# A change to a kernel

A Trainium2 kernel in Tile for eight cores. Each change is traced through the code before it is run; then its result is given, and at the end why.

## The reference

~~~python
import math
import jax, jax.numpy as jnp
from jax import lax
import numpy as np
D_MODEL = 1024
BATCH = 1
SEQ = 1024
DEPTH = 2
N_A = max(1, DEPTH // 2)
N_B = DEPTH - N_A
D_CONV = D_MODEL
CONV_K = 3
N_HEADS = 16
HEAD_DIM = D_MODEL // N_HEADS
D_ATTN = N_HEADS * HEAD_DIM
Q_BLOCK = 128
EPS = 1e-6
kernel_name = "yoco_shortconv_stickbreaking_adaln"
def rmsnorm(x, g):
    xf = x.astype(jnp.float32)
    y = xf * lax.rsqrt(jnp.mean(xf * xf, axis=-1, keepdims=True) + EPS)
    return (y * g.astype(jnp.float32)).astype(x.dtype)
def modulation(c, w, b, n):
    m = jax.nn.silu(c) @ w + b
    return jnp.split(m, n, axis=-1)
def modulated_norm(x, g, shift, scale):
    return rmsnorm(x, g) * (1.0 + scale[:, None, :]) + shift[:, None, :]
def causal_dwconv(u, w):
    return lax.conv_general_dilated(
        u, w[:, None, :].astype(u.dtype), window_strides=(1,),
        padding=[(CONV_K - 1, 0)], dimension_numbers=("NWC", "WIO", "NWC"),
        feature_group_count=u.shape[-1])
def short_conv_layer(x, c, mod_w, mod_b, norm_g, w_in, conv_w, w_out):
    shift, scale, gate = modulation(c, mod_w, mod_b, 3)
    h = modulated_norm(x, norm_g, shift, scale)
    proj = h @ w_in
    b_gate, c_gate, u, z = jnp.split(proj, 4, axis=-1)
    y = b_gate * causal_dwconv(c_gate * u, conv_w)
    y = y * jax.nn.silu(z)
    return x + gate[:, None, :] * (y @ w_out)
def stick_breaking_attention(q, k, v):
    seq = q.shape[2]
    inv_sqrt_d = 1.0 / math.sqrt(q.shape[-1])
    outs = []
    for i in range(seq // Q_BLOCK):
        q0 = i * Q_BLOCK
        kend = q0 + Q_BLOCK
        qb = q[:, :, q0:kend].astype(jnp.float32)
        kb = k[:, :, :kend].astype(jnp.float32)
        vb = v[:, :, :kend]
        z = jnp.einsum('bhqd,bhkd->bhqk', qb, kb) * inv_sqrt_d
        qpos = q0 + jnp.arange(Q_BLOCK)[:, None]
        kpos = jnp.arange(kend)[None, :]
        mask = kpos < qpos
        log_beta = jax.nn.log_sigmoid(z)
        log_1m_beta = jnp.where(mask, log_beta - z, 0.0)
        suffix = lax.cumsum(log_1m_beta, axis=3, reverse=True) - log_1m_beta
        a = jnp.where(mask, jnp.exp(log_beta + suffix), 0.0)
        outs.append(jnp.einsum('bhqk,bhkd->bhqd', a.astype(vb.dtype), vb))
    return jnp.concatenate(outs, axis=2)
def split_heads(t):
    b, s, _ = t.shape
    return t.reshape(b, s, N_HEADS, HEAD_DIM).transpose(0, 2, 1, 3)
def stick_breaking_layer(x, c, k, v, mod_w, mod_b, norm_g, w_qz, w_out):
    shift, scale, gate = modulation(c, mod_w, mod_b, 3)
    h = modulated_norm(x, norm_g, shift, scale)
    proj = h @ w_qz
    q, z = jnp.split(proj, 2, axis=-1)
    o = stick_breaking_attention(split_heads(q), k, v)
    b, _, s, _ = o.shape
    o = o.transpose(0, 2, 1, 3).reshape(b, s, D_ATTN)
    o = o * jax.nn.silu(z)
    return x + gate[:, None, :] * (o @ w_out)
def setup_float32(seed: int = 0) -> dict:
    key = jax.random.key(0)
    ks = jax.random.split(key, 20)
    D = D_MODEL
    nrm = lambda k, shape, s: jax.random.normal(k, shape, jnp.float32) * s
    return {
        "x": nrm(ks[0], (BATCH, SEQ, D), 1.0),
        "c": nrm(ks[1], (BATCH, D), 1.0),
        "a_mod_w": nrm(ks[2], (N_A, D, 3 * D), 0.02),
        "a_mod_b": nrm(ks[3], (N_A, 3 * D), 0.01),
        "a_norm_g": 1.0 + nrm(ks[4], (N_A, D), 0.02),
        "a_w_in": nrm(ks[5], (N_A, D, 4 * D_CONV), D ** -0.5),
        "a_conv_w": nrm(ks[6], (N_A, CONV_K, D_CONV), CONV_K ** -0.5),
        "a_w_out": nrm(ks[7], (N_A, D_CONV, D), D_CONV ** -0.5),
        "kv_mod_w": nrm(ks[8], (D, 2 * D), 0.02),
        "kv_mod_b": nrm(ks[9], (2 * D,), 0.01),
        "kv_norm_g": 1.0 + nrm(ks[10], (D,), 0.02),
        "w_kv": nrm(ks[11], (D, 2 * D_ATTN), D ** -0.5),
        "b_mod_w": nrm(ks[12], (N_B, D, 3 * D), 0.02),
        "b_mod_b": nrm(ks[13], (N_B, 3 * D), 0.01),
        "b_norm_g": 1.0 + nrm(ks[14], (N_B, D), 0.02),
        "b_w_qz": nrm(ks[15], (N_B, D, 2 * D_ATTN), D ** -0.5),
        "b_w_out": nrm(ks[16], (N_B, D_ATTN, D), D_ATTN ** -0.5),
        "final_norm_g": 1.0 + nrm(ks[17], (D,), 0.02),
    }
def reference_float32(x, c, a_mod_w, a_mod_b, a_norm_g, a_w_in, a_conv_w, a_w_out,
              kv_mod_w, kv_mod_b, kv_norm_g, w_kv,
              b_mod_w, b_mod_b, b_norm_g, b_w_qz, b_w_out, final_norm_g):
    k = v = None
    for layer in range(DEPTH):
        if layer < N_A:
            x = short_conv_layer(x, c, a_mod_w[layer], a_mod_b[layer], a_norm_g[layer],
                                 a_w_in[layer], a_conv_w[layer], a_w_out[layer])
        else:
            if layer == N_A:
                kv_shift, kv_scale = modulation(c, kv_mod_w, kv_mod_b, 2)
                hkv = modulated_norm(x, kv_norm_g, kv_shift, kv_scale)
                k_flat, v_flat = jnp.split(hkv @ w_kv, 2, axis=-1)
                k, v = split_heads(k_flat), split_heads(v_flat)
            j = layer - N_A
            x = stick_breaking_layer(x, c, k, v, b_mod_w[j], b_mod_b[j], b_norm_g[j],
                                     b_w_qz[j], b_w_out[j])
    return rmsnorm(x, final_norm_g)
_drawn_inputs = setup_float32
def setup_float32(seed=0):
    import zlib
    import numpy as np
    out = dict(_drawn_inputs(seed))
    spreads = {}
    factors = {'a_mod_b': 3.91,
     'a_norm_g': 3.72,
     'kv_mod_b': 8.0,
     'kv_norm_g': 8.0,
     'b_mod_b': 8.0,
     'b_norm_g': 8.0,
     'final_norm_g': 2.885}
    for name, (base, spread) in spreads.items():
        noise = np.random.default_rng([zlib.crc32(name.encode()), seed]).standard_normal(out[name].shape)
        drawn = base * np.exp(spread * noise) if base else spread * noise
        out[name] = __import__('jax').numpy.asarray(drawn.astype(out[name].dtype))
    for name, factor in factors.items():
        out[name] = (out[name] * factor).astype(out[name].dtype)
    return out
def setup_inputs():
    return {k: jnp.asarray(v).astype(jnp.bfloat16) for k, v in setup_float32(0).items()}
def reference(**inputs):
    out = reference_float32(**{k: v.astype(jnp.float32) for k, v in inputs.items()})
    return jax.tree.map(lambda v: v.astype(jnp.bfloat16), out)
~~~

## The kernel

This version passes the check below.

~~~python
from concourse import mybir, bass
AF = mybir.ActivationFunctionType
OP = mybir.AluOpType
AX = mybir.AxisListType
bf = mybir.dt.bfloat16
f16 = mybir.dt.float16
f32 = mybir.dt.float32
RG = [list(range(8))]
EPS = 1e-6
def input_shard_spec():
    ax = ("core_a", "core_b", "hbm")
    return {
        "a_mod_w": (None, None, ax),
        "a_mod_b": (None, ax),
        "kv_mod_w": (None, ax),
        "kv_mod_b": (ax,),
        "b_mod_w": (None, None, ax),
        "b_mod_b": (None, ax),
    }
def kernel(tc, ins, outs):
    nc = tc.nc
    ins = {k: t[tuple(slice(None) for _ in t.shape)] for k, t in ins.items()}
    PS = bass.MemoryType.PSUM
    with (
        tc.tile_pool(name="sb", bufs=1) as sb,
        tc.tile_pool(name="wk", bufs=2) as wk,
        tc.tile_pool(name="pbig", bufs=2, space=PS) as pbig,
        tc.tile_pool(name="pt", bufs=2, space=PS) as pt,
        tc.tile_pool(name="pm", bufs=1, space=PS) as pmm,
        tc.manual_schedule(),
    ):
        x = ins["x"][0]
        out = outs[0][0]
        queue = []
        def bulk(dst, src, depth=4):
            d = nc.sync.dma_start(out=dst, in_=src)
            if len(queue) >= depth:
                tc.add_manual_dep(
                    d.ins, queue[-depth].ins.name,
                    mybir.DependencyInfo(mybir.DependencyClass.Sync, mybir.DependencyReason.DATA),
                    reason="bounds the transfers in flight",
                )
            queue.append(d)
            return d
        def load_after(dst, src, after):
            d = nc.sync.dma_start(out=dst, in_=src)
            tc.add_manual_dep(
                d.ins, after.ins.name,
                mybir.DependencyInfo(mybir.DependencyClass.Sync, mybir.DependencyReason.DATA),
                reason="keeps the exchange first",
            )
        def rows8(ap):
            return ap.rearrange("(a b) -> a b", b=128)
        def kxn(ap):
            return ap.rearrange("(a p) c -> p a c", p=128)
        warm0 = sb.tile([1, 1], f32, name="warm0")
        nc.vector.memset(warm0[:], 0.0)
        idle = sb.tile([128, 512], bf, name="idle")
        nc.vector.memset(idle[:], 0.0)
        vid = nc.vector.partition_id()
        nc.scalar.activation(warm0[:], warm0[:], AF.Silu)
        vecs = sb.tile([16, 128], bf, name="vecs")
        vecs2 = sb.tile([16, 128], bf, name="vecs2")
        nc.scalar.dma_start(out=vecs[0:8, :], in_=rows8(ins["c"][0]))
        bmoda = sb.tile([1, 384], bf, name="bmoda")
        nc.scalar.dma_start(out=bmoda[:], in_=ins["a_mod_b"])
        nc.scalar.dma_start(out=vecs[8:16, :], in_=rows8(ins["a_norm_g"][0]))
        wam = sb.tile([128, 8, 384], bf, name="wam", tag="s6")
        amw = kxn(ins["a_mod_w"][0])
        for k0, k1 in ((0, 3), (3, 6), (6, 8)):
            bulk(wam[:, k0:k1], amw[:, k0:k1])
        pid = nc.sync.partition_id()
        hh = (pid >> 2).with_bounds(min_val=0, max_val=1)
        g4 = (pid & 3).with_bounds(min_val=0, max_val=3)
        xtt = sb.tile([128, 4, 1024], bf, name="xtt", tag="s8x")
        xh = sb.tile([4, 1024], bf, name="xh")
        def load_x(s, j):
            bulk(xtt[:, 2 * s + j, :], x[bass.ds(hh * 256 + (512 * s + 128 * j), 128), :])
        wins = [sb.tile([128, 8, 2, 256], bf, name=f"win{i}", tag=("s8a", "s8b")[i]) for i in range(2)]
        winv = ins["a_w_in"][0].rearrange("(a p) (g c) -> p a g c", p=128, g=4)
        def load_win(i, j):
            src = (2, 1, 3, 0)[2 * i + j]
            for k0 in (0, 4):
                bulk(wins[i][:, k0:k0 + 4, j], winv[:, k0:k0 + 4, src, bass.ds(g4 * 256, 256)])
        load_x(0, 0)
        load_x(0, 1)
        load_win(0, 0)
        load_win(0, 1)
        load_x(1, 0)
        load_x(1, 1)
        nc.sync.dma_start(out=xh[0:2, :], in_=x[bass.ds(hh * 254, 2), :])
        nc.sync.dma_start(out=xh[2:4, :], in_=x[bass.ds(hh * 256 + 510, 2), :])
        cwr = sb.tile([3, 256], bf, name="cwr")
        nc.sync.dma_start(out=cwr[:], in_=ins["a_conv_w"][0][:, bass.ds(g4 * 256, 256)])
        load_win(1, 0)
        load_win(1, 1)
        wkm = sb.tile([128, 8, 640], bf, name="wkm")
        kmw = kxn(ins["kv_mod_w"])
        bmw = kxn(ins["b_mod_w"][0])
        xo = sb.tile([128, 1024], bf, name="xo")
        for s in range(4):
            nc.sync.dma_start(out=xo[32 * s:32 * s + 32, :], in_=x[bass.ds(pid * 32 + 256 * s, 32), :])
        wao = sb.tile([128, 8, 1024], bf, name="wao", tag="s16")
        aow = kxn(ins["a_w_out"][0])
        def load_wao(o0, o1):
            for o in range(o0, o1):
                for k0 in (0, 4):
                    bulk(wao[:, k0:k0 + 4, o * 256:(o + 1) * 256], aow[:, k0:k0 + 4, o * 256:(o + 1) * 256], 3 if o > 1 else 4)
        load_wao(0, 2)
        for k0 in (0, 4):
            bulk(wkm[:, k0:k0 + 4, 0:256], kmw[:, k0:k0 + 4], 3)
        for k0, k1 in ((0, 3), (3, 6), (6, 8)):
            bulk(wkm[:, k0:k1, 256:640], bmw[:, k0:k1], 3)
        load_wao(2, 4)
        wp = sb.tile([128, 8, 4, 128], bf, name="wp")
        wqv = ins["b_w_qz"][0].rearrange("(a p) (g c) -> p a g c", p=128, g=2)
        wkv = ins["w_kv"].rearrange("(a p) (g c) -> p a g c", p=128, g=2)
        def wp_source(g, k0):
            v = wqv[:, :, g] if g < 2 else wkv[:, :, g - 2]
            return v[:, k0:k0 + 4, bass.ds(pid * 128, 128)]
        for g in (2, 0):
            for k0 in (0, 4):
                bulk(wp[:, k0:k0 + 4, g], wp_source(g, k0), 2)
        wbo = sb.tile([128, 8, 1024], bf, name="wbo")
        gfin = sb.tile([128, 256], bf, name="gfin")
        for c in range(4):
            nc.sync.dma_start(
                out=gfin[c * 32:(c + 1) * 32, :],
                in_=ins["final_norm_g"][c * 256:(c + 1) * 256].unsqueeze(0).broadcast_to([32, 256]),
            )
        ident = sb.tile([128, 128], bf, name="ident")
        nc.gpsimd.memset(ident[:], 0.0)
        nc.gpsimd.affine_select(
            out=ident[:], in_=ident[:], compare_op=OP.not_equal, fill=1.0, base=0,
            pattern=[[-1, 128]], channel_multiplier=1,
        )
        identh = sb.tile([128, 128], f16, name="identh")
        nc.gpsimd.tensor_copy(identh[:], ident[:])
        negh = sb.tile([128, 128], f16, name="negh")
        nc.gpsimd.tensor_scalar(negh[:], ident[:], -1.0, None, op0=OP.mult)
        floor = sb.tile([128, 1024], bf, name="floor")
        nc.gpsimd.memset(floor[:], 0.0)
        nc.gpsimd.affine_select(
            out=floor[:, 896:1024], in_=floor[:, 896:1024], compare_op=OP.is_ge, fill=1.0, base=-1,
            pattern=[[-1, 128]], channel_multiplier=1,
        )
        mhalf = sb.tile([128, 1], f32, name="mhalf")
        nc.gpsimd.memset(mhalf[:], -0.5)
        ones = sb.tile([128, 128], f32, name="ones")
        nc.gpsimd.memset(ones[:], 1.0)
        onesq = sb.tile([128, 128], bf, name="onesq")
        nc.gpsimd.memset(onesq[:], 1.0)
        onesb = sb.tile([128, 2], bf, name="onesb")
        nc.gpsimd.memset(onesb[:, 0:1], 1.0)
        nc.gpsimd.memset(onesb[:, 1:2], 0.0)
        quad = sb.tile([128, 4, 32], f32, name="quad")
        nc.gpsimd.tensor_tensor(quad[:, 0], ident[:, 0:32], ident[:, 32:64], OP.add)
        nc.gpsimd.tensor_tensor(quad[:, 1], ident[:, 64:96], ident[:, 96:128], OP.add)
        nc.gpsimd.tensor_tensor(quad[:, 0], quad[:, 0], quad[:, 1], OP.add)
        for c in range(1, 4):
            nc.gpsimd.tensor_copy(quad[:, c], quad[:, 0])
        def keep_warm(n):
            ps = pmm.tile([128, 512], f32, name="mm")
            for _ in range(n):
                nc.tensor.matmul(ps[:], ident[:], idle[:], start=True, stop=True)
        flags = sb.tile([128, 8], f32, name="flags")
        nc.gpsimd.memset(flags[:, 0:4], 0.0)
        nc.gpsimd.memset(flags[:, 4:8], 1.0)
        def rstd_of(ssq, n, name):
            ms = wk.tile([n, 1], f32, name=f"ms{name}")
            nc.vector.tensor_scalar(ms[:], ssq, 1.0 / 1024, EPS, op0=OP.mult, op1=OP.add)
            r = wk.tile([n, 1], f32, name=f"r{name}")
            nc.gpsimd.tensor_tensor(r[:], ms[:], mhalf[0:n, :], OP.pow)
            return r
        def hilo(src, shape, name):
            hl = sb.tile([*shape, 2], bf, name=name)
            nc.vector.tensor_copy(hl[..., 0], src)
            nc.vector.tensor_tensor(hl[..., 1], src, hl[..., 0], OP.subtract)
            return hl
        def interleave(*gens):
            gens = list(gens)
            while gens:
                gens = [g for g in gens if next(g, g) is not g]
        def opened(dsts):
            cm = tc.collective(replica_groups=RG, shared_outs=dsts, sems=len(dsts))
            cc = cm.__enter__()
            left = [len(dsts)]
            def sender(k):
                def send(src, **pattern):
                    inc = cc.remote_dma_broadcast_einops(dsts[k], src, remote_sem=cc.sems[k], **pattern)
                    cc.wait_inc(cc.sems[k], inc, acquire=[dsts[k]])
                    left[0] -= 1
                    if not left[0]:
                        cm.__exit__(None, None, None)
                return send
            return [sender(k) for k in range(len(dsts))]
        yrs = [sb.tile([128, 8, 2, 32], bf, name=f"yr{h}") for h in range(2)]
        xall = [sb.tile([128, 8, 8, 64], bf, name=f"xall{h}") for h in range(2)]
        modall = [sb.tile([128, 8, n], f32, name=f"modall{n}") for n in (3, 5)]
        send_mod1, send_mod2, send_y0, send_y1, send_x0, send_x1 = opened(
            [t[:] for t in modall] + [t[:].rearrange("p r c t -> p r (c t)") for t in yrs]
            + [t[:].rearrange("p r k t -> p r (k t)") for t in xall]
        )
        GATHER = dict(repeat="R p f -> S p R f")
        SCATTER = dict(rearrange="R p S f -> S p R f")
        vc = sb.tile([128, 38], f32, name="vc")
        fl = sb.tile([128, 1], f32, name="fl")
        nc.vector.tensor_copy(fl[:], flags[:, bass.ds(vid, 1)])
        keep_warm(5)
        pv = pt.tile([128, 64], bf, name="t")
        nc.tensor.transpose(pv[:, 0:8], vecs[0:8, :], ident[0:8, 0:8])
        sc = sb.tile([128, 8], f32, name="sc")
        nc.scalar.activation(sc[:], pv[:, 0:8], AF.Silu)
        sc2 = hilo(sc[:], [128, 8], "sc2")
        keep_warm(3)
        def modulate(w, nblk, bias, name, send, ps):
            for j in range(nblk):
                for k in range(8):
                    nc.tensor.matmul(ps[:, j, :], w[:, k, j * 128:(j + 1) * 128], sc2[:, k, :], start=(k == 0), stop=False)
                nc.tensor.matmul(
                    ps[:, j, :], bias[0:1, j * 128:(j + 1) * 128], onesb[0:1, :], start=False, stop=True
                )
                yield
            m = sb.tile([128, nblk], f32, name=name)
            nc.vector.tensor_reduce(m[:], ps[:], axis=AX.X, op=OP.add)
            send(m[:], **GATHER)
        for _ in modulate(wam, 3, bmoda, "moda", send_mod1, pt.tile([128, 3, 2], f32, name="t")):
            pass
        moda = modall[0][:].rearrange("p r j -> p (r j)")
        gsa = sb.tile([128, 8], f32, name="gsa")
        sha = moda[:, 0:8]
        gatea = moda[:, 16:24]
        hT = sb.tile([128, 8, 516], bf, name="hT", tag="s8h")
        ssqx = sb.tile([128, 8], f32, name="ssqx")
        rx = sb.tile([128, 8], f32, name="rx")
        def squares(eng, rows, n, c):
            if eng is nc.scalar:
                junk = wk.tile([n, 1024], bf, name="junk")
                eng.activation(junk[:], rows, AF.Square, accum_out=ssqx[0:n, c:c + 1])
            else:
                junk = sb.tile([n, 1024], bf, name="junkd", tag="jd")
                eng.tensor_tensor_reduce(junk[:], rows, rows, 1.0, 0.0, OP.mult, OP.add, ssqx[0:n, c:c + 1])
        def rstds(n, c):
            nc.gpsimd.tensor_scalar(rx[0:n, c:c + 1], ssqx[0:n, c:c + 1], 1024 * EPS, None, op0=OP.add)
            nc.gpsimd.tensor_tensor(rx[0:n, c:c + 1], rx[0:n, c:c + 1], mhalf[0:n, :], OP.pow)
        def normed(rows, n, c):
            xn = wk.tile([n, 1024], bf, name="xn")
            nc.vector.tensor_scalar(xn[:], rows, rx[0:n, c:c + 1], 32.0, op0=OP.mult, op1=OP.mult)
            return xn
        def modulated(dst, src, k):
            if k < 4:
                nc.scalar.activation(dst, src, AF.Identity, scale=gsa[:, k:k + 1], bias=sha[:, k:k + 1])
            else:
                nc.vector.tensor_scalar(dst, src, gsa[:, k:k + 1], sha[:, k:k + 1], op0=OP.mult, op1=OP.add)
        def transposed_x(p, xn):
            for k in range(8):
                nc.tensor.transpose(p[:, k], xn[:, k * 128:(k + 1) * 128], ident[:])
        xoT = sb.tile([128, 8, 128], bf, name="xoT")
        cu = sb.tile([128, 2, 2, 258], bf, name="cu")
        x1T = [sb.tile([128, 8, 64], f32, name=f"x1T{h}") for h in range(2)]
        x1hl = {}
        def proj_a(ps, i, js, s, cbs=(0, 1)):
            for cb in cbs:
                for n, k in enumerate((4, 0, 5, 1, 6, 2, 7, 3)):
                    for j in ((js,) if isinstance(js, int) else js):
                        nc.tensor.matmul(
                            ps[:, cb * 256:cb * 256 + 256] if isinstance(js, int) else ps[:, j, cb * 256:cb * 256 + 256], wins[i][:, k, j, cb * 128:cb * 128 + 128],
                            hT[:, k, 4 + s * 256:260 + s * 256], start=(n == 0), stop=(n == 7),
                        )
        def halo():
            ph = pmm.tile([128, 2, 2, 4], f32, name="po")
            for j in range(2):
                for cb in range(2):
                    for k in range(8):
                        nc.tensor.matmul(
                            ph[:, j, cb, :], wins[0][:, k, j, cb * 128:cb * 128 + 128], hT[:, k, 0:4],
                            start=(k == 0), stop=(k == 7),
                        )
            uh = sb.tile([128, 2, 4], f32, name="uh")
            nc.vector.tensor_copy(uh[:], ph[:, 0])
            ch = sb.tile([128, 2, 4], f32, name="ch")
            nc.vector.tensor_tensor(ch[:], ph[:, 1], uh[:], OP.mult)
            nc.vector.tensor_scalar(cu[:, 0, :, 0:2], ch[:, :, 0:2], fl[:], None, op0=OP.mult)
            nc.vector.tensor_copy(cu[:, 1, :, 0:2], ch[:, :, 2:4])
        cvs = [sb.tile([128, 2, 256], f32, name=f"cv{s}") for s in range(2)]
        def conv(s, j, cbs=(0, 1)):
            for cb in cbs:
                w, src, acc = vc[:, 32 + 2 * j + cb:33 + 2 * j + cb], cu[:, s, cb, j:j + 256], cvs[s][:, cb]
                if j == 2:
                    nc.vector.tensor_scalar(acc, src, w, None, op0=OP.mult)
                else:
                    nc.vector.scalar_tensor_tensor(acc, src, w, acc, OP.mult, OP.add)
        def gated_z(s, sz):
            csz = wk.tile([128, 512], f32, name="csz")
            nc.vector.tensor_tensor(csz[:], cvs[s][:].rearrange("p a b -> p (a b)"), sz[:], OP.mult)
            return csz
        def gated_c(s, p1):
            u = wk.tile([128, 512], f32, name="u")
            nc.scalar.copy(u[:], p1[:, 0])
            nc.vector.tensor_tensor(
                cu[:, s, :, 2:258], p1[:, 1].rearrange("p (a b) -> p a b", a=2), u[:].rearrange("p (a b) -> p a b", a=2), OP.mult
            )
        def gated_block(s, cb, p):
            u = wk.tile([128, 256], f32, name="ub", tag="u")
            nc.scalar.copy(u[:], p[:, 0])
            nc.vector.tensor_tensor(cu[:, s, cb, 2:258], p[:, 1], u[:], OP.mult)
        def proj_uc(p, s, cb, j):
            for n, k in enumerate((4, 0, 5, 1, 6, 2, 7, 3)):
                nc.tensor.matmul(
                    p[:, j], wins[0][:, k, j, cb * 128:cb * 128 + 128], hT[:, k, 4 + s * 256:260 + s * 256],
                    start=(n == 0), stop=(n == 7),
                )
        def silu_z(p2):
            sz = wk.tile([128, 512], f32, name="sz")
            nc.scalar.activation(sz[:], p2[:], AF.Silu)
            return sz
        last_y = [None]
        def send_y(s, p2, csz, send):
            y = wk.tile([128, 8, 2, 32], bf, name="y", tag="k1")
            last_y[0] = nc.vector.tensor_tensor(
                y[:], p2[:].rearrange("p (c S t) -> p S c t", c=2, S=8), csz[:].rearrange("p (c S t) -> p S c t", c=2, S=8), OP.mult
            )
            send(y[:].rearrange("p r c t -> p r (c t)"), **SCATTER)
        def out_a(px, s, half):
            yr = yrs[s]
            for o in range(4):
                for k in range(8):
                    nc.tensor.matmul(
                        px[:, o, :], wao[:, k, (half * 4 + o) * 128:(half * 4 + o + 1) * 128],
                        yr[:].rearrange("p (a g) c t -> p g c a t", a=2)[:, k // 2, k % 2], start=(k == 0), stop=(k == 7)
                    )
        sqs = [sb.tile([128, 8, 64], bf, name=f"sq{s}") for s in range(2)]
        def residual(px, s, half):
            o = slice(half * 4, half * 4 + 4)
            x1 = x1T[s]
            for j in range(4):
                k = half * 4 + j
                nc.vector.scalar_tensor_tensor(
                    x1[:, k], px[:, j], gatea[:, k:k + 1], xoT[:, k, s * 64:(s + 1) * 64], OP.mult, OP.add
                )
            nc.scalar.activation(sqs[s][:, o], x1[:, o], AF.Square)
        def rstd_1(s):
            pss = pt.tile([64, 1], f32, name="t")
            for k in range(8):
                nc.tensor.matmul(pss[:], sqs[s][:, k, :], onesb[:, 0:1], start=(k == 0), stop=(k == 7))
            return rstd_of(pss[:], 64, "1")
        def spread(r):
            dg = wk.tile([64, 64], f32, name="dg")
            nc.vector.tensor_scalar(dg[:], ident[0:64, 0:64], r[:], None, op0=OP.mult)
            prb = pt.tile([128, 64], f32, name="t")
            nc.tensor.matmul(prb[:], ones[0:64, :], dg[:], start=True, stop=True)
            return prb
        last_xn1 = [None]
        def send_x(s, prb, send):
            xn1 = wk.tile([128, 8, 64], bf, name="xn1", tag="k1")
            last_xn1[0] = nc.vector.tensor_tensor(xn1[:], x1T[s][:], prb[:].unsqueeze(1).broadcast_to([128, 8, 64]), OP.mult)
            send(xn1[:].rearrange("p k t -> p (k t)"), **GATHER)
        keep_warm(5)
        p0a = pt.tile([128, 4, 256], bf, name="t")
        p0b = pt.tile([128, 4, 256], bf, name="t")
        squares(nc.scalar, xtt[:, 0, :], 128, 0)
        squares(nc.scalar, xtt[:, 1, :], 128, 1)
        rstds(128, 0)
        rstds(128, 1)
        nc.gpsimd.dma_start(out=vecs2[0:8, :], in_=rows8(ins["kv_norm_g"]))
        nc.gpsimd.dma_start(out=vecs2[8:16, :], in_=rows8(ins["b_norm_g"][0]))
        bmodb = sb.tile([1, 640], bf, name="bmodb")
        nc.gpsimd.dma_start(out=bmodb[:, 0:256], in_=ins["kv_mod_b"].unsqueeze(0))
        nc.gpsimd.dma_start(out=bmodb[:, 256:640], in_=ins["b_mod_b"])
        xn0 = normed(xtt[:, 0, :], 128, 0)
        xn1 = normed(xtt[:, 1, :], 128, 1)
        pv2 = pmm.tile([128, 64], bf, name="po")
        nc.tensor.transpose(pv2[:, 0:16], vecs[0:16, :], ident[0:16, 0:16])
        nc.vector.tensor_copy(vc[:, 8:16], pv2[:, 8:16])
        for j, xn in ((0, xn0), (1, xn1)):
            for k in (4, 0, 5, 1, 6, 2, 7, 3):
                p = p0a if k < 4 else p0b
                nc.tensor.transpose(p[:, k % 4, j * 128:j * 128 + 128], xn[:, k * 128:(k + 1) * 128], ident[:])
        keep_warm(2)
        nc.vector.scalar_tensor_tensor(gsa[:], moda[:, 8:16], 1.0, vc[:, 8:16], OP.add, OP.mult)
        for k in range(8):
            modulated(hT[:, k, 4:260], (p0a if k < 4 else p0b)[:, k % 4, :], k)
        squares(nc.vector, xtt[:, 3, :], 128, 3)
        squares(nc.scalar, xtt[:, 2, :], 128, 2)
        squares(nc.scalar, xh[:], 4, 4)
        rstds(128, 3)
        rstds(128, 2)
        rstds(4, 4)
        xn3 = normed(xtt[:, 3, :], 128, 3)
        xn2 = normed(xtt[:, 2, :], 128, 2)
        xnh = normed(xh[:], 4, 4)
        p1 = pbig.tile([128, 2, 512], f32, name="big")
        proj_a(p1, 0, (0, 1), 0)
        gated_c(0, p1)
        p2 = pt.tile([128, 8, 128], bf, name="t")
        p3 = pt.tile([128, 8, 128], bf, name="t")
        transposed_x(p3, xn3)
        transposed_x(p2, xn2)
        ph = pmm.tile([128, 8, 4], bf, name="po")
        for k in range(8):
            nc.tensor.transpose(ph[:, k, :], xnh[:, k * 128:(k + 1) * 128], ident[0:4, 0:4])
        hh1 = sb.tile([128, 8, 4], f32, name="hh1")
        nc.vector.tensor_tensor(hh1[:], ph[:], gsa[:].unsqueeze(2).broadcast_to([128, 8, 4]), OP.mult)
        nc.vector.tensor_tensor(hT[:, :, 0:4], hh1[:], sha.unsqueeze(2).broadcast_to([128, 8, 4]), OP.add)
        pv3 = pmm.tile([128, 64], bf, name="mm")
        for cb in range(2):
            nc.tensor.transpose(pv3[:, cb * 4:cb * 4 + 3], cwr[:, cb * 128:(cb + 1) * 128], ident[0:3, 0:3])
        nc.vector.tensor_copy(vc[:, 32:38].rearrange("p (j c) -> p c j", c=2), pv3[:, 0:8].rearrange("p (c j) -> p c j", c=2)[:, :, 0:3])
        pz = pbig.tile([128, 512], f32, name="big")
        proj_a(pz, 1, 0, 0)
        for j, p in ((1, p3), (0, p2)):
            for k in range(8):
                dst, src = hT[:, k, 260 + 128 * j:388 + 128 * j], p[:, k, :]
                if j == 0:
                    nc.scalar.activation(dst, src, AF.Identity, scale=gsa[:, k:k + 1], bias=sha[:, k:k + 1])
                else:
                    nc.vector.tensor_scalar(dst, src, gsa[:, k:k + 1], sha[:, k:k + 1], op0=OP.mult, op1=OP.add)
        sz0 = silu_z(pz)
        conv(0, 2)
        halo()
        conv(0, 1)
        conv(0, 0)
        pb = pmm.tile([128, 512], f32, name="mm")
        proj_a(pb, 1, 1, 0)
        csz = gated_z(0, sz0)
        send_y(0, pb, csz, send_y0)
        p1 = [pbig.tile([128, 2, 256], f32, name="big") for _ in range(2)]
        for j in range(2):
            proj_uc(p1[0], 1, 0, j)
        gated_block(1, 0, p1[0])
        po = pt.tile([128, 8, 128], bf, name="t")
        for k in range(8):
            nc.tensor.transpose(po[:, k, :], xo[:, k * 128:(k + 1) * 128], ident[:])
        nc.scalar.copy(xoT[:], po[:])
        pv4 = pt.tile([128, 64], bf, name="t")
        nc.tensor.transpose(pv4[:, 0:16], vecs2[:], ident[0:16, 0:16])
        nc.vector.tensor_copy(vc[:, 16:32], pv4[:, 0:16])
        px0 = [pmm.tile([128, 4, 64], f32, name="mm")]
        mods = modulate(wkm, 5, bmodb, "mod2", send_mod2, pmm.tile([128, 5, 2], f32, name="po"))
        next(mods)
        next(mods)
        out_a(px0[0], 0, 0)
        conv(1, 2, (0,))
        conv(1, 1, (0,))
        conv(1, 0, (0,))
        residual(px0[0], 0, 0)
        proj_uc(p1[1], 1, 1, 0)
        px0.append(pt.tile([128, 4, 64], f32, name="t"))
        out_a(px0[1], 0, 1)
        residual(px0[1], 0, 1)
        mod2 = modall[1]
        mkv = sb.tile([128, 16], f32, name="mkv")
        mb = sb.tile([128, 24], f32, name="mb")
        gsk = sb.tile([128, 8], f32, name="gsk")
        gsb = sb.tile([128, 8], f32, name="gsb")
        for _ in mods:
            pass
        keep_warm(1)
        r0 = rstd_1(0)
        nc.vector.tensor_copy(mkv[:].rearrange("p (r j) -> p r j", j=2), mod2[:, :, 0:2])
        nc.vector.tensor_copy(mb[:].rearrange("p (r j) -> p r j", j=3), mod2[:, :, 2:5])
        nc.vector.scalar_tensor_tensor(gsk[:], mkv[:, 8:16], 1.0, vc[:, 16:24], OP.add, OP.mult)
        nc.vector.scalar_tensor_tensor(gsb[:], mb[:, 8:16], 1.0, vc[:, 24:32], OP.add, OP.mult)
        proj_uc(p1[1], 1, 1, 1)
        keep_warm(1)
        wpf = sb.tile([128, 4, 8, 128], bf, name="wpf")
        def fold_p(eng, g, k0, k1):
            for k in range(k0, k1):
                scale = (gsb if g < 2 else gsk)[:, k:k + 1]
                if eng is nc.scalar:
                    eng.mul(wpf[:, g, k], wp[:, k, g], scale)
                else:
                    eng.tensor_scalar(wpf[:, g, k], wp[:, k, g], scale, None, op0=OP.mult)
        fold_p(nc.scalar, 2, 0, 4)
        prb0 = spread(r0)
        send_x(0, prb0, send_x0)
        for k0 in (0, 4):
            load_after(wp[:, k0:k0 + 4, 3], wp_source(3, k0), last_xn1[0])
        fold_p(nc.gpsimd, 2, 4, 8)
        gated_block(1, 1, p1[1])
        conv(1, 2, (1,))
        conv(1, 1, (1,))
        conv(1, 0, (1,))
        pz = pbig.tile([128, 512], f32, name="big")
        proj_a(pz, 1, 0, 1)
        sz1 = silu_z(pz)
        nc.scalar.activation(warm0[:], warm0[:], AF.Sigmoid)
        shk = hilo(mkv[:, 0:8], [128, 8], "shk")
        shb = hilo(mb[:, 0:8], [128, 8], "shb")
        csz = gated_z(1, sz1)
        pb = pmm.tile([128, 512], f32, name="mm")
        proj_a(pb, 1, 1, 1)
        dgk = sb.tile([128, 8, 128], bf, name="dgk")
        def gate_diagonals(k0, k1):
            for k in range(k0, k1):
                nc.gpsimd.tensor_scalar(dgk[:, k], ident[:], mb[:, 16 + k:17 + k], None, op0=OP.mult)
        gate_diagonals(0, 4)
        send_y(1, pb, csz, send_y1)
        gate_diagonals(4, 8)
        fold_p(nc.scalar, 0, 0, 4)
        fold_p(nc.vector, 0, 4, 8)
        grow = sb.tile([128, 1024], bf, name="grow")
        b2 = sb.tile([128, 4], f32, name="b2")
        def load_wbo(k0, k1, after):
            for k in range(k0, k1):
                load_after(wbo[:, k], ins["b_w_out"][0][k * 128:(k + 1) * 128, :], after)
        for k0 in (0, 4):
            load_after(wp[:, k0:k0 + 4, 1], wp_source(1, k0), last_y[0])
        load_wbo(0, 4, last_y[0])
        def shifted(gs):
            pb2 = pbig.tile([128, 4, 2], f32, name="big")
            for g in gs:
                for k in range(8):
                    nc.tensor.matmul(pb2[:, g, :], wp[:, k, g, :], (shb if g < 2 else shk)[:, k, :], start=(k == 0), stop=(k == 7))
            for g in gs:
                nc.vector.tensor_reduce(b2[:, g:g + 1], pb2[:, g:g + 1, :], axis=AX.X, op=OP.add)
        def gate_rows():
            pg = pbig.tile([128, 8, 128], f32, name="big")
            for k in range(8):
                nc.tensor.matmul(pg[:, k, :], onesq[:], dgk[:, k], start=True, stop=True)
            nc.scalar.copy(grow[:, 0:512], pg[:, 0:4].rearrange("p a b -> p (a b)"))
            nc.scalar.copy(grow[:, 512:1024], pg[:, 4:8].rearrange("p a b -> p (a b)"))
        nfold = [0]
        def fold(eng, n):
            for _ in range(n):
                if nfold[0] < 16:
                    k, c = nfold[0] // 2, nfold[0] % 2
                    nfold[0] += 1
                    w = wbo[:, k, c * 512:(c + 1) * 512]
                    eng.tensor_tensor(w, w, grow[:, c * 512:(c + 1) * 512], OP.mult)
        qkv = sb.tile([128, 2, 1024], bf, name="qkv")
        qT, kT = qkv[:, 0, :], qkv[:, 1, :]
        vT = sb.tile([128, 1025], f16, name="vT")
        nc.gpsimd.memset(vT[:, 0:1], 0.0)
        dv = sb.tile([128, 8, 128], f16, name="dv")
        zs = sb.tile([128, 1024], f32, name="zs")
        ps_z, sgz = {}, {}
        def project(ps, h, g):
            cols = slice(h * 512, h * 512 + 512)
            for k in range(8):
                if k == 4:
                    yield
                rhs = xall[h][:, :, k, :].rearrange("p r (a t) -> p a r t", a=2)
                nc.tensor.matmul(ps[:], wpf[:, g, k, :], rhs, start=(k == 0), stop=(k == 7))
            bias = b2[:, g:g + 1]
            if g == 0:
                nc.scalar.activation(qT[:, cols], ps[:], AF.Identity, bias=bias)
            elif g == 2:
                nc.scalar.activation(kT[:, cols], ps[:], AF.Identity, bias=bias)
            elif g == 3:
                c0 = h * 512
                nc.scalar.activation(vT[:, c0 + 1:c0 + 513], ps[:], AF.Identity, bias=bias)
            else:
                ps_z[h], sgz[h] = ps, wk.tile([128, 512], f32, name="sgz", tag="u")
                nc.scalar.activation(sgz[h][:], ps[:], AF.Sigmoid, bias=bias)
        def turn_v(h):
            c0 = h * 512
            p = pt.tile([128, 4, 128], f32, name="t")
            for j in range(4):
                for d, one in enumerate((identh, negh)):
                    t0 = c0 + j * 128 + d
                    nc.tensor.matmul(p[:, j, :], vT[:, t0:t0 + 128], one[:], start=(d == 0), stop=(d == 1))
            nc.scalar.copy(dv[:, h * 4:h * 4 + 4, :], p[:])
        sbuf = [sb.tile([128, 2, 1024], f32, name=f"sbuf{i}", tag=("s8a", "s8b")[i]) for i in range(2)]
        Pt = sb.tile([128, 3, 2, 1024], f16, name="Pt", tag="s8x")
        aTb = sb.tile([128, 2, 2, 8, 128], f16, name="aTb", tag="s8h")
        falls = sb.tile([128, 4, 8, 256], bf, name="falls", tag="s16")
        gTs = [sb.tile([128, 8, 32], bf, name=f"gT{h}") for h in range(4)]
        grs = [sb.tile([128, 8, 32], bf, name=f"gr{h}") for h in range(4)]
        LAST = 2
        EARLY = [n for n in range(4) if n != LAST]
        PARTS = 2
        QP = 128 // PARTS
        ORDER = (1, 0, 3, 2, 6, 7, 4, 5)
        def weigh(i):
            u = ORDER.index(i)
            n = 128 * (i + 1)
            zt = [pbig.tile([128, 1024], f32, name="big") for _ in range(2)]
            for c0 in range(0, n, 512):
                c1 = min(n, c0 + 512)
                for e in range(2):
                    rows = slice(e * 64, e * 64 + 64)
                    nc.tensor.matmul(zt[e][:, c0:c1], qT[rows, i * 128:(i + 1) * 128], kT[rows, c0:c1], start=True, stop=True)
            for e in range(2):
                nc.scalar.activation(sbuf[u % 2][:, e, 0:n], zt[e][:, 0:n], AF.Sigmoid, scale=-0.125)
        def stick(i, e):
            u = ORDER.index(i)
            n = 128 * (i + 1)
            P, s = Pt[:, u % 3, e, 0:n], sbuf[u % 2][:, e, 0:n]
            nc.vector.tensor_tensor_scan(P[:, ::-1], s[:, ::-1], floor[:, 1024 - n:1024][:, ::-1], 1.0, OP.mult, OP.max)
            nc.gpsimd.affine_select(
                out=P[:, n - 128:n], in_=P[:, n - 128:n], compare_op=OP.is_ge, fill=0.0, base=-1,
                pattern=[[-1, 128]], channel_multiplier=1,
            )
        def turn(i):
            u = ORDER.index(i)
            for e in range(2):
                P = Pt[:, u % 3, e, :]
                p = pt.tile([128, 8, 128], f16, name="t")
                for j in range(i + 1):
                    nc.tensor.transpose(p[:, j, :], P[:, j * 128:(j + 1) * 128], identh[:])
                nc.scalar.copy(aTb[:, u % 2, e, 0:i + 1, :], p[:, 0:i + 1, :])
        def apply(i):
            u = ORDER.index(i)
            po = pmm.tile([128, 128], f32, name="po")
            nc.tensor.matmul(po[:], identh[:], vT[:, i * 128:(i + 1) * 128], start=True, stop=False)
            for j in range(i + 1):
                for e in range(2):
                    rows = slice(e * 64, e * 64 + 64)
                    nc.tensor.matmul(po[rows, :], dv[:, j, rows], aTb[:, u % 2, e, j, :], start=False, stop=(j == i))
            pos[i] = po
        pos = {}
        def gate(i):
            po = pos.pop(i)
            S0 = (i % 2) * 4
            nc.vector.tensor_tensor(
                gTs[i // 2][:, S0:S0 + 4, :], po[:].rearrange("p (S t) -> p S t", t=32),
                zs[:, i * 128:(i + 1) * 128].rearrange("p (S t) -> p S t", t=32), OP.mult,
            )
        senders = []
        def finish(n, slot):
            s, a = n // 2, n % 2
            gr = grs[n]
            fall = falls[:, n]
            ps = (pbig if slot == "big" else pmm).tile([128, 256], f32, name=slot)
            for j in range(2):
                for q in range(2):
                    for c in range(4):
                        nc.tensor.matmul(
                            ps[c * 32:c * 32 + 32, j * 128:(j + 1) * 128], x1hl[s][:, c * 2 + j, a * 32:a * 32 + 32, q], ident[:],
                            start=(j == 0 and q == 0), stop=False, tile_position=(0, c * 32),
                        )
            yield
            for k in range(8):
                for c in range(4):
                    nc.tensor.matmul(
                        ps[c * 32:c * 32 + 32, :], gr[:, k, :], wbo[:, k, c * 256:c * 256 + 256], start=False, stop=(k == 7),
                        tile_position=(0, c * 32),
                    )
            junk = wk.tile([128, 256], bf, name="junk2", tag="junk")
            ssq = wk.tile([128, 1], f32, name="ssqf")
            nc.scalar.activation(junk[:], ps[:], AF.Square, accum_out=ssq[:])
            yield
            pss = pt.tile([128, 1], f32, name="t")
            nc.tensor.matmul(pss[:], quad[:].rearrange("p a b -> p (a b)"), ssq[:], start=True, stop=True)
            r = rstd_of(pss[:], 128, "f")
            yield
            fin = wk.tile([128, 256], bf, name="fin")
            nc.vector.scalar_tensor_tensor(fin[:], ps[:], r[:], gfin[:], OP.mult, OP.mult)
            ov = out.rearrange("(n r t) f -> n t r f", n=4, r=8)
            if n == LAST:
                for q in range(PARTS):
                    senders[7 + q](fin[q * QP:q * QP + QP, :], **GATHER)
            else:
                senders[4 + EARLY.index(n)](fin[:], **GATHER)
            for c in range(4):
                (nc.scalar if n == LAST and c % 2 else nc.sync).dma_start(
                    out=ov[n, :, :, c * 256:(c + 1) * 256], in_=fall[c * 32:c * 32 + 32],
                )
        parts = {}
        px1 = []
        def step(op, arg):
            i = int(arg[0]) if arg[:1].isdigit() else 0
            if op == "P":
                key = arg[0:2]
                if key not in parts:
                    parts[key] = project(pmm.tile([128, 512], f32, name=arg[3:]), i, int(arg[1]))
                next(parts[key], None)
            elif op == "B":
                shifted([int(c) for c in arg])
            elif op == "w":
                fold_p(nc.scalar if arg[3] == "a" else nc.vector, i, int(arg[1]), int(arg[2]))
            elif op == "O":
                if i == 0:
                    px1[:] = [pt.tile([128, 4, 64], f32, name="t") for _ in range(2)]
                out_a(px1[i], 1, i)
                residual(px1[i], 1, i)
            elif op == "R":
                px1.append(rstd_1(1))
            elif op == "Q":
                px1.append(spread(px1.pop()))
            elif op == "U":
                send_x(1, px1.pop(), send_x1)
                load_wbo(4, 8, last_xn1[0])
            elif op == "h":
                x1hl[i] = hilo(x1T[i][:], [128, 8, 64], f"x1hl{i}")
            elif op == "H":
                hl = x1hl[i] = sb.tile([128, 8, 64, 2], bf, name=f"x1hl{i}")
                nc.scalar.copy(hl[..., 0], x1T[i][:])
                nc.gpsimd.tensor_tensor(hl[..., 1], x1T[i][:], hl[..., 0], OP.subtract)
            elif op == "d":
                gate_diagonals(i * 4, i * 4 + 4)
            elif op == "E":
                gate_rows()
            elif op == "S":
                nc.vector.scalar_tensor_tensor(zs[:, i * 512:i * 512 + 512], ps_z[i][:], b2[:, 1:2], sgz[i][:], OP.add, OP.mult)
            elif op == "s":
                half = zs[:, i * 512:i * 512 + 512]
                nc.scalar.activation(half, ps_z[i][:], AF.Identity, bias=b2[:, 1:2])
                nc.gpsimd.tensor_tensor(half, half, sgz[i][:], OP.mult)
            elif op == "V":
                turn_v(i)
            elif op == "Z":
                weigh(i)
            elif op == "C":
                stick(i, int(arg[1]))
            elif op == "T":
                turn(i)
            elif op == "A":
                apply(i)
            elif op == "g":
                gate(i)
            elif op == "X":
                if not senders:
                    senders.extend(opened(
                        [g[:] for g in grs] + [falls[:, n] for n in EARLY]
                        + [falls[q * QP:q * QP + QP, LAST] for q in range(PARTS)]
                    ))
                senders[i](gTs[i][:], **SCATTER)
            elif op == "F":
                if i not in parts:
                    parts[i] = finish(i, arg[2:])
                    next(parts[i])
                next(parts[i], None)
            elif op == "Y":
                parts[i] = finish(i, arg[1:])
                next(parts[i])
            elif op == "k":
                ps = pt.tile([128, 512], f32, name="t")
                for _ in range(i):
                    nc.tensor.matmul(ps[:], ident[:], idle[:], start=True, stop=True)
            elif op == "K":
                keep_warm(i)
            elif op == "G":
                fold(nc.vector if arg == "d" else nc.gpsimd, 1)
        plan = """B20 P02apo w348a P02bpo w104a w048d h0 O0 O1 B31 E P00amm R P00bmm P01apo Gd Z1 Gp w148d Q P01bpo Gp
            w304d Gp U Z0 C11 Gp C10 Gd P03amm C01 Gp C00 Z3 P03bmm S0 Gd T1 C31 Z2 P12apo T0 C21 C30 Gp P10amm
            V0 h1 P12bpo P10bmm Gd A1 T3 g1 Z6 Gp A0 Gp P13amm C20 Gd g0 P13bmm Gp C60 T2 Z7 P11amm P11bmm V1
            C61 X0 A3 Gp Gp s1 C70 Z4 T6 Y0mm F00 g3 C71 C41 Z5 A2 g2 F01 X1 T7 A6 C40 Y2big F02 g6 Y1mm T4 F10
            A7 C50 C51 g7 F11 T5 X3 A4 F12 g4 Y3mm A5 g5 F30 X2 F31 F20 F32 F21 F22"""
        for st in plan.split():
            step(st[0], st[1:])
~~~

## The check

Each version is built for the chip and then run in the instruction-level simulator with its race detector on. The run must end, and the outputs must be finite and agree with the reference within bounds. A version can fail by a data race, a semaphore race, a deadlock, NaN or inf, wrong values, a read of memory that it has not written, or a refusal by the build. The simulator fills memory that was never written with NaN and refuses most reads of bytes that still belong to an earlier tile. Tile gives a tile its slot at its first write; tiles of one tag take their slots in the order in which the code first writes them, while other ready work may be reordered; a deadlock over slots is found when the kernel is built.

## Change 1, to the kernel above

~~~diff
--- before.py
+++ after.py
@@ -463,6 +463,12 @@
         nc.vector.scalar_tensor_tensor(gsb[:], mb[:, 8:16], 1.0, vc[:, 24:32], OP.add, OP.mult)
         proj_uc(p1[1], 1, 1, 1)
         keep_warm(1)
+        mbg = sb.tile([128, 8], bf, name="mbg")
+        nc.gpsimd.tensor_copy(mbg[:], mod2[:, :, 4])
+        grow = sb.tile([128, 1024], bf, name="grow")
+        pgs = [pmm.tile([128, 4, 128], f32, name=nm) for nm in ("po", "mm")]
+        for k in range(8):
+            nc.tensor.matmul(pgs[k // 4][:, k % 4, :], mbg[:, k:k + 1].broadcast_to([128, 128]), ident[:], start=True, stop=True)
         wpf = sb.tile([128, 4, 8, 128], bf, name="wpf")
         def fold_p(eng, g, k0, k1):
             for k in range(k0, k1):
@@ -478,6 +484,8 @@
             load_after(wp[:, k0:k0 + 4, 3], wp_source(3, k0), last_xn1[0])
         fold_p(nc.gpsimd, 2, 4, 8)
         gated_block(1, 1, p1[1])
+        for c in range(2):
+            nc.scalar.copy(grow[:, c * 512:(c + 1) * 512], pgs[c][:].rearrange("p a b -> p (a b)"))
         conv(1, 2, (1,))
         conv(1, 1, (1,))
         conv(1, 0, (1,))
@@ -490,16 +498,9 @@
         csz = gated_z(1, sz1)
         pb = pmm.tile([128, 512], f32, name="mm")
         proj_a(pb, 1, 1, 1)
-        dgk = sb.tile([128, 8, 128], bf, name="dgk")
-        def gate_diagonals(k0, k1):
-            for k in range(k0, k1):
-                nc.gpsimd.tensor_scalar(dgk[:, k], ident[:], mb[:, 16 + k:17 + k], None, op0=OP.mult)
-        gate_diagonals(0, 4)
         send_y(1, pb, csz, send_y1)
-        gate_diagonals(4, 8)
         fold_p(nc.scalar, 0, 0, 4)
         fold_p(nc.vector, 0, 4, 8)
-        grow = sb.tile([128, 1024], bf, name="grow")
         b2 = sb.tile([128, 4], f32, name="b2")
         def load_wbo(k0, k1, after):
             for k in range(k0, k1):
@@ -514,12 +515,6 @@
                     nc.tensor.matmul(pb2[:, g, :], wp[:, k, g, :], (shb if g < 2 else shk)[:, k, :], start=(k == 0), stop=(k == 7))
             for g in gs:
                 nc.vector.tensor_reduce(b2[:, g:g + 1], pb2[:, g:g + 1, :], axis=AX.X, op=OP.add)
-        def gate_rows():
-            pg = pbig.tile([128, 8, 128], f32, name="big")
-            for k in range(8):
-                nc.tensor.matmul(pg[:, k, :], onesq[:], dgk[:, k], start=True, stop=True)
-            nc.scalar.copy(grow[:, 0:512], pg[:, 0:4].rearrange("p a b -> p (a b)"))
-            nc.scalar.copy(grow[:, 512:1024], pg[:, 4:8].rearrange("p a b -> p (a b)"))
         nfold = [0]
         def fold(eng, n):
             for _ in range(n):
@@ -688,10 +683,6 @@
                 hl = x1hl[i] = sb.tile([128, 8, 64, 2], bf, name=f"x1hl{i}")
                 nc.scalar.copy(hl[..., 0], x1T[i][:])
                 nc.gpsimd.tensor_tensor(hl[..., 1], x1T[i][:], hl[..., 0], OP.subtract)
-            elif op == "d":
-                gate_diagonals(i * 4, i * 4 + 4)
-            elif op == "E":
-                gate_rows()
             elif op == "S":
                 nc.vector.scalar_tensor_tensor(zs[:, i * 512:i * 512 + 512], ps_z[i][:], b2[:, 1:2], sgz[i][:], OP.add, OP.mult)
             elif op == "s":
@@ -733,7 +724,7 @@
                 keep_warm(i)
             elif op == "G":
                 fold(nc.vector if arg == "d" else nc.gpsimd, 1)
-        plan = """B20 P02apo w348a P02bpo w104a w048d h0 O0 O1 B31 E P00amm R P00bmm P01apo Gd Z1 Gp w148d Q P01bpo Gp
+        plan = """B20 P02apo w348a P02bpo w104a w048d h0 O0 O1 B31 P00amm R P00bmm P01apo Gd Z1 Gp w148d Q P01bpo Gp
             w304d Gp U Z0 C11 Gp C10 Gd P03amm C01 Gp C00 Z3 P03bmm S0 Gd T1 C31 Z2 P12apo T0 C21 C30 Gp P10amm
             V0 h1 P12bpo P10bmm Gd A1 T3 g1 Z6 Gp A0 Gp P13amm C20 Gd g0 P13bmm Gp C60 T2 Z7 P11amm P11bmm V1
             C61 X0 A3 Gp Gp s1 C70 Z4 T6 Y0mm F00 g3 C71 C41 Z5 A2 g2 F01 X1 T7 A6 C40 Y2big F02 g6 Y1mm T4 F10
~~~

### Trace

1. The hunks in order.
 - Hunk 1: adds `mbg` ([128,8] bf, SBUF), written on GpSimd from `mod2[:, :, 4]`; moves `grow` earlier; adds `pgs`, two PSUM tiles [128,4,128] f32 with tags "po" and "mm" of pool `pm` (bufs=1); adds eight matmuls with a broadcast stationary operand.
 - Hunk 2: adds two `nc.scalar.copy` from `pgs[c]` into `grow`, after `gated_block(1, 1, p1[1])`.
 - Hunk 3: removes `dgk`, `gate_diagonals`, its two calls, and the old `grow` allocation.
 - Hunk 4: removes `gate_rows` and its "big" tile.
 - Hunks 5 and 6: remove ops "d" and "E", and the `E` token of the plan.

2. Values of `mbg`. `modall[1]` is [128, 8, 5] f32, indexed p, r, j. `mb` is built by `mb[:].rearrange("p (r j) -> p r j", j=3), mod2[:, :, 2:5]`, so mb column 3r+j equals mod2[:, r, 2+j]. The gate was mb columns 16..23, that is 16+k = 3r+j. For k=0: 16 = 3·5+1, so mod2[:, 5, 3]. For k=1: 17 = 3·5+2, mod2[:, 5, 4]. For k=2: 18 = 3·6+0, mod2[:, 6, 2]. For k=7: 23 = 3·7+2, mod2[:, 7, 4].
 The new line takes mod2[:, k, 4] for k=0..7, which are mb columns 2, 5, 8, 11, 14, 17, 20, 23. Is that the same set? Only if each core's share holds one shift, one scale and one gate block.

3. What each core's share holds. The input spec shards `b_mod_w: (None, None, ax)`, so the last dimension of 3072 is split over eight cores into 384 contiguous columns each, if the sharding is contiguous. Then core r holds global columns 384r..384r+383, three blocks 3r, 3r+1, 3r+2. Gate is global columns 2048..3071, blocks 16..23. The untouched code agrees with this: `gsb` reads mb[:, 8:16] as scale, `shb` reads mb[:, 0:8] as shift, and in layer A `gatea = moda[:, 16:24]` with `moda` flattened "p (r j)". The local blocks come from `wkm[:, :, 256:640]`, loaded as `bmw[:, k0:k1]` in unchanged column order, and `modulate` writes ps[:, j] from column block j, with j=2,3,4 being the b blocks. So block index 3r+j is the order by which all consumers index.

4. Following the mismatch. New `mbg[:, k]` = global block 3k+2: blocks 2, 5 (shift), 8, 11, 14 (scale), 17, 20, 23 (gate). The expected block for k is 16+k. Only k=7 agrees (23 = 23). For k=0 the new column is shift block 2, expected gate block 16. Seven of eight 128-column groups of `grow` hold other modulation values.
 Could a different shard order rescue it? The order (core_a, core_b, hbm) might permute which core holds which piece, but the same mod2 columns feed `gsb` and `shb` through the flat order, which the passing version relies on; both the flat 16..23 reading and the stride-3 reading cannot be the gate.

5. Effect of the error on outputs. `fold` multiplies `wbo[:, k, c*512...]` by `grow`, so the second layer's output x1 + gate·(o@w_out) uses wrong gates. Modulation is silu(c) @ w with w of scale 0.02: c entries are normal, silu rms near 0.6, sum over 1024 gives about 0.02·32·0.6 ≈ 0.38, plus bias 0.01·8 = 0.08. Wrong gates are thus independent numbers of the same spread as the right ones. The change in the branch is of the branch's own size times about 1.4. The branch: h has norm gain g≈8 for the b and kv norms, v is of order 8 or more, silu(z) with z of order 8, attention weights sum below 1; o·silu(z) is several to tens, and o@w_out of like size. Times 0.38 this is not small against x, which is of order 1. After the final norm with gain 2.885 the error is large relative to the output. Finite throughout.

6. Does anything fail earlier? The broadcast operand `mbg[:, k:k + 1].broadcast_to([128, 128])` is the stationary operand, bf16, step 0 along the free dimension; dim 0 steps one row. As the product: out[m, n] = sum over p of mbg[p,k]·ident[p,n] = mbg[n,k], the row form wanted, same on every m. The tensor page gives FWL's column step range from -1,023 to 1,024, which includes 0. Dtypes bf16 and bf16 into f32 PSUM are legal. On GpSimd, `tensor_copy` reads SBUF f32 at stride 5 elements and writes bf16 SBUF; no PSUM is touched.

7. Slots of "po" and "mm" (one bank each, 4·128·4 = 2048 bytes, one bank). Before: "po" holds the mod2 tile [128,5,2], whose last reader is the `tensor_reduce` in `for _ in mods: pass`. "mm" holds in turn px0[0], read by `residual(px0[0], 0, 0)`, then `keep_warm(1)`, twice, which nothing reads. The pgs matmuls come after these in TensorE order. They wait for the mod2 exchange through `mbg`.
 After: next "mm" writer is `proj_a(pb, 1, 1, 1)`, and `pgs[1]` is freed by the scalar copy after `gated_block(1, 1, p1[1])`. Does ScalarE reach that copy before anything needing pb? Its earlier work is `fold_p(nc.scalar, 2, 0, 4)` and the copy in `gated_block`, which reads p1[1], completed by `proj_uc(p1[1], 1, 1, 1)` earlier. `silu_z(pz)` follows it. No cycle. Next "po" writer is P02apo in the plan, later still.
 The eight matmuls use start=True within a bank on disjoint columns, each also stop=True, so nothing accumulates across them; a cleared bit does not alter data.

8. Removed parts. `gate_rows` took a "big" slot between `shifted([3, 1])` and Z1; dropping it leaves the rotation of two slots shorter by one, and every "big" tile still has its readers ahead in the plan. `onesq` becomes unread, which is harmless. `grow` is written before the first `Gd`. No remaining token starts with "d" or "E" in the plan. Space falls by `dgk`, 8·128·2 = 2048 bytes, against 16 for `mbg`.

9. `mod2` read on GpSimd: its arrival is awaited by `cc.wait_inc(cc.sems[k], inc, acquire=[dsts[k]])`, naming the same tile that `mkv` and `mb` read, so the new read is ordered as those are.

10. Weighing. Build, slots and ordering close on the printed lines. The certain fault is the gate index: `mod2[:, :, 4]` picks flat b blocks 2, 5, ..., 23 in place of 16..23. It holds on every schedule and leaves finite, wrong second-layer gates. The forecast is wrong values.

Verdict before the run: it gives wrong values (chance of passing: 3 in 100).

### Result

The version gave wrong values.

~~~text
AssertionError: relative error 3.685812e-01 > 2e-2
assert 0.3685811625322457 < 0.02
~~~

## Trying a fix

Steps 3 and 4 already found this fault. The message's relative error of 3.685812e-01, against the bound 2e-2, fits `grow` filled from `mod2[:, :, 4]`. A repair can fill `mbg` from columns 16 to 23 of `mb`.

~~~diff
--- before.py
+++ after.py
@@ -465,5 +465,5 @@
         keep_warm(1)
         mbg = sb.tile([128, 8], bf, name="mbg")
-        nc.gpsimd.tensor_copy(mbg[:], mod2[:, :, 4])
+        nc.gpsimd.tensor_copy(mbg[:], mb[:, 16:24])
         grow = sb.tile([128, 1024], bf, name="grow")
         pgs = [pmm.tile([128, 4, 128], f32, name=nm) for nm in ("po", "mm")]
~~~

`mb[:, 16:24]` holds exactly the gate values that `gate_diagonals` read, rounded to bfloat16 once as before, and each matmul against `ident` returns them as a row on every partition. The source is written by VectorE just above, so GpSimd gains only that wait, with no cycle. No tile or byte is added. The small remaining risk is a second fault in the values, hidden so far. Chance of passing: 95 in 100.

The patched version passed the check.

The run confirms that with `mbg` taken from `mb[:, 16:24]` the outputs are within bounds and that the build and race detector accept the early use of "po" and "mm"; the patched version was not run on a chip. The patch cures the fault and adds no order beyond what the data needs. It gives up the direct read of `mod2`, so `mbg` now waits for VectorE's copy into `mb`.

## Why change 1 failed

The rule is the code's own flattening, `mb[:].rearrange("p (r j) -> p r j", j=3)`: entry (r, 2+j) of `mod2` is block 3r+j, and the gate is blocks 16 to 23. Before the change, the removed `mb[:, 16 + k:17 + k]` indexed through that flattened copy. A chip would be harmed too, since it would read the same wrong elements; no chip was run.

The trace in hindsight. Steps 2 to 4 decided it, and their block numbers recount correctly. Step 5 is false where it compares the branch with "x, which is of order 1": `residual` has already made the stream `x1` = x + gate·(y @ w_out). With `a_norm_g` scaled by 3.72 the projections are near 4, so the gated product y is in the hundreds or near it, and x1 is in the tens. The gated attention branch is in the tens too, by the sizes that step 5 gives, so wrong gates still show clearly. The condition in step 3, "if the sharding is contiguous", is settled: the kernel above and the patched version both passed reading flat blocks 16 to 23 as the gate. The pass of the patched version also shows that the build takes the broadcast stationary operand of step 6 and that the "po" and "mm" slots of step 7 do not deadlock.

To carry over. When a change reads a gathered tile directly in place of a flattened copy, map each new index to its global block number and compare it, for every k, with the block the removed line read.
